# A change to a kernel

A Trainium2 kernel in raw Bass. Each change is traced through the code before it is run; then its result is given, and at the end why.

## The inputs

From the reference program:

~~~python
D_MODEL = 1024
BATCH = 1
SEQ = 256
DEPTH = 2
GRID_W = 64
CTX_LEN = 256
Q_BLOCK = 128
ROPE_BASE = 10000.0
EPS = 1e-6
MLA_HEADS = 8
MLA_NOPE = 64
MLA_ROPE = 32
MLA_QK = MLA_NOPE + MLA_ROPE
MLA_V = 64
MLA_Q_RANK = 384
MLA_KV_RANK = 256
GQA_HEADS = 8
GQA_KV_HEADS = 2
GQA_GROUP = GQA_HEADS // GQA_KV_HEADS
GQA_DIM = 64
FOUR_GROUPS = 4
FOUR_GROUP_DIM = 128
FOUR_WIDTH = FOUR_GROUPS * FOUR_GROUP_DIM
D_FF = 2816
CONV_W = 3
N_BRANCH = 3
KV_COLS = MLA_KV_RANK + MLA_ROPE + 2 * GQA_KV_HEADS * GQA_DIM
Q_COLS = MLA_Q_RANK + GQA_HEADS * GQA_DIM
FOUR_START = KV_COLS + Q_COLS
GATE_START = FOUR_START + FOUR_WIDTH
IN_COLS = GATE_START + N_BRANCH * D_MODEL
N_MIXERS = 3
D_HEAD = 64
ROT_DIM = D_HEAD // 4
ROPE_THETA = 500000.0
PLE_DIM = 256
RMS_EPS = 1e-6
NEG_INF = -1e30
N_NORMS = 8
A_PAIRS = ((128, 1), (512, 4), (2048, 16))
A_HEADS = 8
A_BLOCK = 64
B_HEADS = 16
B_KV_HEADS = 4
B_RADIUS = 128
B_BLOCK = 128
C_HEADS = 16
NA_ROWS = 8
NA_COLS = 16
NA_QC = 16
def setup_inputs(seed=0):
    out = dict(first_inputs(seed))
    for name, value in second_inputs(seed + 1).items():
        if name != "x":
            out[name + "_2"] = value
    return out
def setup_inputs(seed=0):
    import zlib
    import numpy as np
    out = dict(_drawn_inputs(seed))
    spreads = {}
    factors = {'g_norm1': 8.0,
     'g_norm2': 5.304,
     'g_cq': 8.0,
     'g_ckv': 8.0,
     'g_qn_mla': 8.0,
     'g_kn_mla': 8.0,
     'g_qn_gqa': 8.0,
     'g_kn_gqa': 8.0,
     'conv_b': 6.952,
     'b_sink_2': 8.0,
     'norm_g_2': 8.0}
    for name, (base, spread) in spreads.items():
        noise = np.random.default_rng([zlib.crc32(name.encode()), seed]).standard_normal(out[name].shape)
        drawn = base * np.exp(spread * noise) if base else spread * noise
        out[name] = __import__('jax').numpy.asarray(drawn.astype(out[name].dtype))
    for name, factor in factors.items():
        out[name] = (out[name] * factor).astype(out[name].dtype)
    return out
~~~

## The kernel

This version passes the check below. Parts that the changes do not touch are left out, as marked.

~~~python
from contextlib import ExitStack
import numpy as np
import concourse.bass as bass
from concourse import mybir
F32 = mybir.dt.float32
F32R = mybir.dt.float32r
ALU = mybir.AluOpType
ACT = mybir.ActivationFunctionType
AX_X = mybir.AxisListType.X
P = 128
T = 256
NT = T // P
D = 1024
KD = D // P
DEPTH = 2
EPS = 1e-6
GRID_W = 64
T_COS = T // 2 + 1
# ... lines 19 to 21 left out
GQA_H, GQA_KV, DH = 8, 2, 64
FG, FD = 4, 128
# ... lines 24 to 29 left out
C_QG = C_CQ + Q_RANK
C_F = C_QG + GQA_H * DH
C_GATE = C_F + FG * FD
IN_SPLITS = [(0, C_KG), (C_KG, C_CQ), (C_CQ, C_QG), (C_QG, C_F), (C_F, C_GATE)]
KV_SPLITS = IN_SPLITS[:2]
# ... lines 35 to 42 left out
SK, SN = 2, 512
# ... lines 44 to 46 left out
PAIRS = 3
CTX, LAT = 0, 1
# ... lines 49 to 55 left out
for _l in range(DEPTH):
# ... lines 57 to 61 left out
for _l in range(DEPTH):
    ROW_PARTS += [(f"kn{_l}", QK), (f"qn{_l}", QK), (f"kg{_l}", DH), (f"qg{_l}", DH)]
ROWS, N_ROWS = offsets(ROW_PARTS)
CONSTS, N_CONSTS = offsets([("ident", P), ("cs", NT * T), ("cd", FD), ("sd", FD),
# ... lines 66 to 72 left out
MODS = {(0, CTX): (0, 4, 8, (0, 1, 4, 8, 11, 14, 17, 19)), (0, LAT): (1, 0, 4, (0, 2, 4, 6)),
        (1, LAT): (1, 4, 8, (0, 2, 4, 6, 8, 10, 12, 14))}
MOD_SLOTS, MOD_W = 4, 32
COUNTS = ("n", "u", "x", "tk", "rq", "rr", "a", "v", "pn", "sa", "sd", "sq", "nt", "ng")
class Stage:
    def __init__(self, kind, counts, before, l=None, s=None, which=None, splits=None, full=None, kc=None, units=None,
                 w=None, conv=None, name=None, heads=None, chunks=None, part=None, j=None, half=None, dup=None, wide=None, blocks=None, pad=None, mod=None):
        self.kind, self.counts = kind, counts
        self.l, self.s, self.which, self.splits, self.full, self.kc, self.units = l, s, which, splits, full, kc, units
        self.w, self.conv, self.name, self.heads, self.chunks, self.part = w, conv, name, heads, chunks, part
        self.j, self.half, self.dup, self.wide, self.blocks, self.pad, self.mod = j, half, dup, wide, blocks, pad, mod
        (self.n, self.u, self.x, self.tk, self.rq, self.rr, self.a, self.v, self.pn, self.sa, self.sd,
         self.sq, self.nt, self.ng) = (before[k] for k in COUNTS)
def plan():
    out = []
    def add(kind, n=0, u=0, x=0, tk=0, rq=0, rr=0, a=0, v=0, pn=0, sa=0, sd=0, sq=0, nt=0, ng=0, **args):
        out.append((kind, dict(n=n, u=u, x=x, tk=tk, rq=rq, rr=rr, a=a, v=v, pn=pn, sa=sa, sd=sd, sq=sq, nt=nt, ng=ng), args))
    def gemm(kind, units, kc, **args):
        add(kind, n=units * len(slot_shapes(kc)), u=units, kc=kc, units=units, **args)
    def attend(name, heads, blocks, s, mod=None):
        used = sum(c["u"] for _, c, _ in out) + 1
        pad = (1 - used) % PAIRS
        add("attn", u=1 + pad, a=heads, tk=heads * blocks * 2 * P // SN, sa=heads // 2, name=name, s=s,
            heads=heads, blocks=blocks, pad=pad, mod=mod)
    add("mod", u=1, mod=(0, 0, 4, ()))
    for l in range(DEPTH):
        for s in (CTX, LAT):
            full = s == LAT or l < DEPTH - 1
            add("norm", rq=2, sq=2, nt=KD, ng=1, s=s, l=l, which="1")
            splits = IN_SPLITS if full else KV_SPLITS
            if not full:
                gemm("in", len(splits), KD, l=l, s=s, splits=splits)
# ... lines 105 to 118 stand in the diff
            if full:
# ... lines 120 to 132 stand in the diff
                gemm("br", 2, 4, l=l, part=0)
                add("four2", u=2, x=2, sd=4)
                gemm("br", 4, 4, l=l, part=1)
                out[-1][1]["rr"] = out[-1][1]["sa"] = 4
                add("gate_rows", u=1, x=1, l=l, s=s, part=2)
                gemm("wo1", 2, KD, s=s, w=("w_o", l))
                out[-1][1]["sq"] = 4
                add("norm", rq=2, nt=KD, ng=1, s=s, l=l, which="2")
                gemm("up", NF // 2, KD, l=l, w=("w_up", l), conv=True)
                out[-1][1]["v"] = NF
                add("gate_rows", u=1, x=1, l=l, s=s, part=5)
                gemm("down", 2, NF, s=s, w=("w_down", l), conv=True)
# ... lines 145 to 148 left out
    def ffn(l, j):
        normed(l, 4 * j, True)
        gemm("up", NF // 2, KD, w=("ffn_wi_2", l, j), conv=False)
        out[-1][1]["v"] = NF
        gemm("down", 2, NF, w=("ffn_wo_2", l, j), conv=False, l=l, j=4 * j + 1, half=0.5)
# ... lines 154 to 156 left out
    for l in range(DEPTH):
        ffn(l, 0)
        normed(l, 2)
        if l == 0:
            gemm("qkv", 3 * A_G * A_H * DH // SN, KD, w=("a_wqkv_2", 0))
            add("rope2", rr=2, heads=2 * A_G * A_H, dup=0)
            add("qkt", tk=A_G * A_H // 2, dup=0)
            attend("a", A_H, A_KEYS // P, LAT)
            gemm("wo2", 2, 4, w=("a_wo_2", 0), l=l, j=3, half=1.0)
        else:
            gemm("qkv", (B_H + 2 * B_KV) * DH // SN, KD, w=("b_wqkv_2", 0))
            add("rope2", rr=2, heads=B_H + B_KV, dup=1)
            add("qkt", tk=B_H // 4 + B_KV // 2, dup=1)
            attend("b", B_H, NT, LAT)
            gemm("wo2", 2, KD, w=("b_wo_2", 0), l=l, j=3, half=1.0)
# ... lines 172 to 175 left out
        gemm("pgate", 2, KD, w=("ple_gate_2", l), l=l, j=7)
        out[-1][1]["pn"] = 1
        gemm("pproj", 2, 2, w=("ple_proj_2", l), l=l, j=7, half=1.0)
        out[-1][1]["sq"] = 4
        gained(l, 7, 1.0)
    stages, before = [], dict.fromkeys(COUNTS, 0)
    for kind, counts, args in out:
        stages.append(Stage(kind, counts, before, **args))
        before = {k: before[k] + counts[k] for k in COUNTS}
# ... lines 185 to 189 left out
def turn_banks(st, s):
    per = st.blocks * 2 * P // SN
    return [st.tk + per * s + j for j in range(per)]
def lo_at(c):
    return 2 * c if c < 4 else c + 4 if c < 8 else 2 * (c - 8) + 1
# ... lines 195 to 199 left out
def loop_shape(st):
    per = len(slot_shapes(st.kc))
    if st.kind not in ("gates", "up", "qkv") or st.units < 2 * PAIRS:
        return 0, 0, st.units
    assert PAIRS * per % RAW == 0 and PAIRS * per % SPLIT == 0
    turns = st.units // PAIRS
    return turns, PAIRS, st.units - turns * PAIRS
def by_residue(st):
    return st.kind == "norm2" and (st.l, st.j) == (0, 2) or st.kind == "qkv" and st.w[0] == "a_wqkv_2"
def rounds(st, j, i, h, ring, lead=0):
    per = len(slot_shapes(st.kc))
    return i * (PAIRS * per // ring) + ((st.n + lead + j * per + h) // ring + 1)
def over_units(eng, st, body, chain=None, steps=0):
# ... lines 213 to 232 left out
def wait_count(eng, sem, value):
    if not isinstance(value, int) or value > 0:
        eng.wait_ge(sem, value)
# ... lines 236 to 250 left out
def build(nc, dram, out):
    with ExitStack() as ctx:
        def sem(name):
            return ctx.enter_context(nc.semaphore(name))
        def sb(name, shape):
            return ctx.enter_context(nc.sbuf_tensor(name, shape, F32))
        raw = sb("raw", [P, RAW, SK, SN])
        resid = [sb("resid_ctx", [P, NT, D]), sb("resid_lat", [P, NT, D])]
        consts = sb("consts", [P, N_CONSTS])
        cols = sb("cols", [P, N_COLS])
        rows = sb("rows", [P, N_ROWS])
        ones = sb("ones", [P, P])
        modT = sb("modT", [P, DEPTH, 6 * KD, 2])
        amul = sb("amul", [P, DEPTH, 2, KD, 2])
        silz = sb("silz", [P, KD, MOD_W])
        ms = sb("ms", [P, 2, 16])
        ssq = sb("ssq", [P, 2, 4])
        rs = sb("rs", [P, 2, 16])
        mhalf = sb("mhalf", [P, 16])
        nmx = sb("nmx", [P, 8])
        den = sb("den", [P, 16])
        rden = sb("rden", [P, 16])
        cbuf = sb("cbuf", [P, 2, 2, T])
        sil = sb("sil", [P, 2, T])
        fprod = sb("fprod", [P, 2, T])
        def region(size, tensors):
            made = []
            for name, offset, shape, dt in tensors:
                with ExitStack() as lay:
                    if offset:
                        lay.enter_context(nc.sbuf_tensor(f"before_{name}", [P, offset], F32))
                    made.append(lay.enter_context(nc.sbuf_tensor(name, shape, dt)))
            sb(f"region_{tensors[0][0]}", [P, size])
            return made
        half = SPLIT * SK * SN
        whi, wlo, modw = region(2 * half, [
            ("whi", 0, [P, SPLIT, SK, SN], F32R), ("wlo", half, [P, SPLIT, SK, SN], F32R),
            ("modw", 0, [P, 2 * MOD_SLOTS, SK, SN], F32)])
        xn, gtB, crT, av, rsB, diag2, junk = region(3 * D, [
            ("xn", 0, [P, NT, D], F32), ("gtB", NT * D, [P, D], F32), ("crT", 0, [P, 2, 5, T], F32R),
            ("av", 0, [P, 2, 2, T], F32), ("rsB", 4 * T, [P, T], F32), ("diag2", 5 * T, [P, NT, P], F32),
            ("junk", 6 * T, [P, 2, T], F32)])
# ... lines 293 to 297 left out
        pp = sb("pp", [P, 3072])
# ... lines 299 to 305 left out
        sizes = [("qkv", NT * W_A), ("qT", 12 * T), ("kT", 12 * T), ("sm", 4 * 513), ("mask", N_MASK + N_ORDER), ("pT", DEPTH * 2 * T)]
        o2, n2 = offsets(sizes)
        (qkv1, qT1, qgT, gT, kT1, kgT, v1, vg, oThi1, oTlo1, fThi1, fTlo1,
         qkvA, qkvB, kdupB, sgate, sgained, qT2, kT2, sm, mask, order, pT, phi, plo, oThi2, oTlo2, fThi2, fTlo2) = region(max(n1, n2), [
# ... lines 310 to 328 left out
             ("b2_sm", o2["sm"], [P, 2, 2, 513], F32),
             ("b2_mask", o2["mask"], [P, NT, A_KEYS + T], F32),
             ("b2_order", o2["mask"] + N_MASK, [P, NT, NT, P], F32),
             ("b2_pT", o2["pT"], [P, DEPTH, 2, T], F32),
             ("b2_phi", 2048, [P, 2, T], F32R),
             ("b2_plo", 2048 + 2 * T, [P, 2, T], F32R),
             ("b2_ohi", 0, [P, KD, T], F32R),
             ("b2_olo", KD * T, [P, KD, T], F32R),
             ("b2_fhi", 0, [P, NF, T], F32R),
             ("b2_flo", NF * T, [P, NF, T], F32R)])
        fourAB = xn.reshape([P, NT * D])[:, :].rearrange("p (g n) -> p g n", g=FG)
        yT = kT1[:, :, T:2 * T]
        diag = {2: pp[:, 2 * KD * P:3 * KD * P], 5: xn[:, 0, :]}
        kdup1 = sil.reshape([P, 2 * T])[:, :].rearrange("p (t k e d) -> p t k e d", t=NT, e=2, d=DH)
        scratch = cbuf.reshape([P, 4 * T])
        osum = scratch[:, :].rearrange("p (z t) -> p z t", z=4)
        squared = xn[:, 0, :]
        modsum = fprod.reshape([P, 2 * T])[:, :]
        def const(name, n):
            return consts[:, CONSTS[name]:CONSTS[name] + n]
        ident = const("ident", P)
        dft_t = const("cs", NT * T).rearrange("p (t n) -> p t n", t=NT)
        rope_tab = {"m": (const("cm", NT * 16), const("sm", NT * 16), 16),
                    "g": (const("cg", NT * 32), const("sg", NT * 32), 32),
                    "2": (const("c2", NT * 8), const("s2", NT * 8), 8),
                    "2a": (const("c2a", NT * 8), const("s2a", NT * 8), 8)}
# ... lines 355 to 357 left out
        G0 = [ctx.enter_context(nc.psum_tensor(f"G{b}", [P, SN], F32)) for b in range(2)]
        S = ctx.enter_context(nc.psum_tensor("S", [P, 4 * SN], F32))
        TB = [ctx.enter_context(nc.psum_tensor(f"TB{b}", [P, SN], F32)) for b in range(2)]
        pairs = [[G0[0][:, :], G0[1][:, :]]] + [[S[:, (2 * z + b) * SN:(2 * z + b + 1) * SN] for b in range(2)] for z in range(2)]
        def acc(st, j, b):
            return pairs[(st.u + j) % PAIRS][b]
# ... lines 364 to 367 left out
        bank_free = [sem("bank0_free"), sem("bank1_free")]
        extra_done = [sem("extra0_done"), sem("extra1_done")]
# ... lines 370 to 396 left out
        four_hi = sem("four_hi")
# ... lines 398 to 444 left out
        def rows_base(st):
            full = st.full if st.kind in ("prep", "ctrans", "heads") else st.s == LAT or st.l < DEPTH - 1
            return 0 if full else C_ASIDE
# ... lines 448 to 460 left out
        def follows_mod(st):
            return st.kind == "gates" and st.part == 1
# ... lines 463 to 469 left out
        def lo_by_pool(st, n0):
            if st.kind in ("wo2", "gates") or st.kind == "down" and not st.conv or st.part is not None and st.kind in ("br", "in") and (st.kind, st.part) != ("br", 1):
                return False
            return n0 % SPLIT == SPLIT - 1
        def turned_banks(st):
            return TB[0][:, :], TB[1][:, :], acc(st, 1, 0), acc(st, 1, 1)
# ... lines 476 to 491 left out
        shared = [st for st in STAGES if st.kind == "prep" and st.full and st.s == LAT]
        def tail(st):
            return {"wo1": 2, "wo2": 2, "down": 0 if st.kind == "down" and inner(st) else 3}.get(st.kind, 0)
        def split_weights(st, j, i, k, on_slot, which=None):
# ... lines 496 to 503 left out
        def over_chunks(eng, st, split, before, between, after, chain=None, steps=0):
# ... lines 505 to 530 left out
        def hi_part(act, n0, n, raw_round, split_round):
# ... lines 532 to 534 left out
            act.copy(whi[:, n0 % SPLIT, z, w], raw[:, n0 % RAW, z, w]).then_inc(hi_done, 1)
# ... lines 536 to 599 left out
        def _(sp):
# ... lines 601 to 636 left out
            sp.dma_start(resid[CTX][:, :, :], dram["ctx"][0].rearrange("(t p) d -> p t d", p=P)).then_inc(ld_ctx, 16)
# ... lines 638 to 690 left out
        def _(pe):
            def mod_unit(st, i):
                g = mod_base[st] + i
                pe.wait_ge(mod_full[g % 2], 16 * MOD_SLOTS * SK * (g // 2 + 1))
                for c in range(SK):
                    for z in range(MOD_SLOTS):
                        mm = pe.matmul(G0[1][z * MOD_W:(z + 1) * MOD_W - 2 * i, :], silz[:, z * SK + c, 2 * i:MOD_W],
                                       modw[:, g % 2 * MOD_SLOTS + z, c, :], start=i == 0 and c == 0,
                                       stop=i == st.mod[2] - 1 and c == SK - 1, skip_group_check=True)
                mm.then_inc(mod_used, 1)
            def mod_fold(st):
                pe.wait_ge(mod_copied, mods.index(st) + 1)
                n = 2 * st.mod[2]
                for q in range(SN // P):
                    mm = pe.matmul(G0[1][:, q * n:(q + 1) * n], modsum[:, q * P:(q + 1) * P], fold[:, MOD_W // 2 - n:],
                                   start=True, stop=True, skip_group_check=True)
                mm.then_inc(mod_folded, 1)
            def turn_rows(st, n):
                pe.wait_ge(diag_done, NT * (st.ng + 1))
                if n == 2:
                    for b in range(2):
                        wait_count(pe, bank_free[b], st.u + 2 - PAIRS)
                for c in range(2):
                    c0 = (2 * n + c) * P
                    for t in range(NT):
                        mm = pe.matmul(turned_banks(st)[n][:, c * T + t * P:c * T + (t + 1) * P], resid[st.s][:, t, c0:c0 + P],
                                       diag2[:, t, :], start=True, stop=True, skip_group_check=True)
                mm.then_inc(turned_done, 2)
            def turn_sum(st):
                wait_count(pe, rows_ready, st.rr - 2 * NT)
                for t in range(NT):
                    for q in (0, 2, 1, 3):
                        mm = pe.matmul(half_turned(st, q)[:, t * P:(t + 1) * P], resid[LAT][:, t, q * P:(q + 1) * P], ident,
                                       start=t == 0 and q < 2, stop=False, is_transpose=True, skip_group_check=True)
                mm.then_inc(old_turned, 1)
                for t in range(NT):
                    pe.wait_ge(factor_diag, NT * seams.index(st) + t + 1)
                    for q in (0, 2, 1, 3):
                        mm = pe.matmul(half_turned(st, q)[:, t * P:(t + 1) * P], seam_rows(st)[:, t, q * P:(q + 1) * P], diag2[:, t, :],
                                       start=False, stop=True, skip_group_check=True)
                        if t == NT - 1 and q >= 2:
                            mm.then_inc(turned_done, 2)
# ... lines 733 to 743 left out
            def turn_by_row(st):
                for b in range(2):
                    wait_count(pe, bank_free[b], st.u + 2 - PAIRS)
                for t in range(NT):
                    pe.wait_ge(diag_done, NT * st.ng + t + 1)
                    for c in range(KD):
                        mm = pe.matmul(turned_banks(st)[c // 2][:, c % 2 * T + t * P:c % 2 * T + (t + 1) * P],
                                       resid[st.s][:, t, c * P:(c + 1) * P], diag2[:, t, :], start=True, stop=True, skip_group_check=True)
                        if t == NT - 1 and c % 2:
                            mm.then_inc(turned_done, 2)
            def product(st, hi, lo, fm, inner_unit=None):
# ... lines 755 to 757 left out
                if st.kind in ("br", "wo2"):
                    heads = before(st, "attn")
                    if branch:
                        spectrum = before(st, "four2")
                elif st.kind == "wo1":
                    merged = before(st, "br")
                def passes(b, j, r, kc, c0, n, first, last, fresh):
                    out_ = acc(st, j, b)
                    if not fm:
                        rows_ = slice(b * P, (b + 1) * P)
                        for c in range(kc):
                            w_hi, w_lo = whi[:, r, c, 0:n], wlo[:, r, c, 0:n]
                            h_hi, h_lo = hi[:, c0 + c, rows_], lo[:, c0 + c, rows_]
                            for z, (x, w) in enumerate(((h_hi, w_hi), (h_hi, w_lo), (h_lo, w_hi))):
# ... lines 772 to 775 left out
                                mm = pe.matmul(out_[:, 0:n], x, w, start=first and c == 0 and z == 0,
                                               stop=last and c == kc - 1 and z == 2, skip_group_check=True)
                        return mm
                    for m in range(2):
                        w0 = m * (SN // 2) + b * P if st.kind == "up" else (2 * b + m) * P
                        for c in range(kc):
# ... lines 782 to 786 left out
                            for z, (w, x) in enumerate(terms):
# ... lines 788 to 791 left out
                                mm = pe.matmul(out_[:, m * T:(m + 1) * T], w, x, start=first and c == 0 and m == 0 and z == 0,
                                               stop=last and c == kc - 1 and z == len(terms) - 1, skip_group_check=True)
                    return mm
                def unit(k, j, i):
                    n = st.splits[k][1] - st.splits[k][0] if st.kind == "in" else 4 * QK if st.kind == "uq" else SN
# ... lines 797 to 799 left out
                    for h, b in order_:
                        kc, r = shapes[h], (st.n + j * per + h) % SPLIT
                        fresh = (k if isinstance(k, int) else j) == 0 and split_by_chunk(st)
                        if b == 0:
# ... lines 804 to 810 left out
                            elif st.kind == "br" and k + branch == 4:
                                pe.wait_ge(opnd_dve, spectrum.sd + 2 * h + 2)
                            elif st.kind == "wo1" and k == 0:
                                pe.wait_ge(opnd_lo, merged.sa + h + 1)
                        if h == 0 and not (st.kind == "br" and st.part == 0):
                            wait_count(pe, bank_free[b], k + (st.u + 1 - PAIRS))
# ... lines 817 to 823 left out
                    if isinstance(k, int) and k == 0 and by_residue(st):
                        pe.wait_ge(rs_ready, st.rq)
                        pe.wait_ge(ld_mask, 48)
                        for to in range(NT):
                            for t in range(NT):
                                mm = pe.matmul(TB[0][:, to:to + 1], order[:, t, to, :], rs[:, t, 1:2], start=t == 0, stop=t == NT - 1)
                        mm.then_inc(order_done, 1)
# ... lines 831 to 834 left out
            def wait_operand(st):
                pe.wait_ge(opnd_lo, st.sa + st.counts["sa"])
                wait_count(pe, opnd_dve, st.sd + st.counts["sd"])
# ... lines 838 to 844 left out
            def attention(st):
                pairs_ = head_pairs(st)
                nb, n = st.blocks, 2 * len(pairs_)
                def scores(s):
# ... lines 849 to 866 left out
                    for both in zip(*parts):
                        for j, (q, k) in enumerate(both):
                            w = k.shape[-1]
                            mm = pe.matmul(S[:, at_[j]:at_[j] + w], q, k, start=True, stop=True, skip_group_check=True)
                            at_[j] += w
                    mm.then_inc(s_done, 1)
# ... lines 873 to 878 left out
                def values(s):
# ... lines 880 to 892 left out
                    for z in range(nb):
                        for j in range(2):
# ... lines 895 to 905 left out
                            mm = pe.matmul(G[j * DH:(j + 1) * DH, rows_q], v, turned_[:, j * nb + z, rows_q],
                                           start=z == 0, stop=z == nb - 1, skip_group_check=True)
                    if t == 1:
                        mm.then_inc(pair_done, 1)
                branches = STAGES[STAGES.index(st) + 1]
                wait_units(pe, bank_free, st.u)
                for s in range(n + VALUE_LAG):
# ... lines 913 to 918 left out
                    if st.mod and s == first_branch(st, n):
                        product(branches, oThi1, oTlo1, True, 0)
# ... lines 921 to 925 left out
            for st in STAGES:
# ... lines 927 to 949 left out
                elif st.kind == "ctrans":
                    pe.wait_ge(rows_ready, st.rr)
                    base = rows_base(st)
                    srcs = [base, base + P] + ([C_CQ + c * P for c in range(Q_RANK // P)] if st.full else [])
                    for n in range(st.counts["tk"]):
                        transposes(st.tk + n, [qkv1[:, t, c0:c0 + P] for c0 in srcs[2 * n:2 * n + 2] for t in range(NT)])
                elif st.kind == "ukv":
                    product(st, crT[:, 0], crT[:, 1], False)
                elif st.kind == "uq":
                    product(st, crT[:, 0, KV_RANK // P:], crT[:, 1, KV_RANK // P:], False)
                elif st.kind == "gqat":
                    transposes(st.tk, [kdup1[:, t, g].rearrange("p e d -> p (e d)") for g in range(GQA_KV) for t in range(NT)])
                    for n in range(1, st.counts["tk"]):
                        c0 = C_QG + (n - 1) * 2 * P
# ... lines 964 to 974 stand in the diff
                        b = g % 2
                        wait_count(pe, bank_free[b], st.u + g // 2 + 1 - PAIRS)
                        pe.matmul(acc(st, g // 2, b)[:, 0:T_COS], const("cd", FD), fourAB[:, g, 0:T_COS], start=True, stop=True,
                                  skip_group_check=True)
                        pe.matmul(acc(st, g // 2, b)[:, T_COS:T], const("sd", FD), fourAB[:, g, T_COS:T], start=True, stop=True,
                                  skip_group_check=True).then_inc(extra_done[b], 1)
                elif st.kind == "mlat":
                    pe.wait_ge(rows_ready, st.rr)
                    for n in range(st.counts["tk"]):
                        src = kcat if n < 4 else qcat
                        h0 = 2 * (n % 4)
                        transposes(st.tk + n, [src[:, t, h * QK:(h + 1) * QK] for h in (h0, h0 + 1) for t in range(NT)], QK)
                    wait_transposed(pe, tr_free, st.tk + st.counts["tk"])
                elif st.kind == "qkt":
                    pe.wait_ge(rows_ready, st.rr)
# ... lines 990 to 996 left out
                    for n in range(st.counts["tk"]):
                        transposes(st.tk + n, blks[4 * n:4 * n + 4])
                    wait_transposed(pe, tr_free, st.tk + st.counts["tk"])
                elif st.kind == "attn":
                    attention(st)
                elif st.kind == "br":
                    if st.part == 0 and first_branch(before(st, "attn"), MLA_H + GQA_H) is not None:
                        product(st, oThi1, oTlo1, True, 1)
                    else:
                        product(st, oThi1, oTlo1, True)
                elif st.kind == "gate_rows":
                    pe.wait_ge(gate_diag, gates.index(st) + 1)
                    for b in range(2):
                        wait_count(pe, bank_free[b], st.u + 1 - PAIRS)
                        pe.matmul(acc(st, 0, b), ones[:, :], diag[st.part][:, b * SN:(b + 1) * SN], start=True, stop=True)\
                          .then_inc(extra_done[b], 1)
# ... lines 1013 to 1022 left out
        def _(act):
# ... lines 1024 to 1053 left out
            def hi_operand(st, c0, c1):
                act.copy(operand(st)[0][:, c0:c1, :], unsplit[:, c0:c1, :]).then_inc(opnd_hi, 1)
            def evac(q, parts):
                act.wait_ge(tr_done[0], q // 2 + 1)
                for src, dst, scale, bias in parts:
                    if scale is None:
                        ins = act.copy(dst, src)
# ... lines 1061 to 1084 left out
            for st in STAGES:
# ... lines 1086 to 1121 left out
                elif st.kind == "in":
                    def rows_in(k, j, i):
                        c0, c1 = st.splits[k]
                        bank(st, 0, k)
                        base = rows_base(st)
                        act.copy(qkv1[:, 0, base + c0:base + c1], acc(st, j, 0)[:, 0:c1 - c0]).then_inc(bank_free[0], 1)
# ... lines 1128 to 1132 left out
                elif st.kind == "gates":
                    prep = before(st, "prep")
                    if prep in shared and st.part == 0:
                        for t in range(NT):
                            for z, (c0, n) in enumerate(((0, KV_RANK), (C_CQ, Q_RANK))):
                                if t or z:
                                    act.wait_ge(rows_squared, 4 * shared.index(prep) + 2 * t + z)
                                act.activation(squared[:, 0:n], qkv1[:, t, c0:c0 + n], ACT.Square, scale=n ** -0.5,
                                               accum_out=ms[:, t, z:z + 1]).then_inc(rows_squared, 1)
                    def scaled_rows(prep):
                        for t in range(NT):
                            act.wait_ge(rs_ready, prep.rq + t + 1)
                            act.copy(vg[:, prep.s * NT + t], qkv1[:, t, C_VG:C_CQ].rearrange("p (k d) -> p k d", d=DH))
                            for z, (c0, n) in enumerate(((0, KV_RANK), (C_CQ, Q_RANK))):
                                c = slice(c0, c0 + n)
                                ins = act.activation(qkv1[:, t, c], qkv1[:, t, c], ACT.Copy, scale=rs[:, t, z:z + 1])
                            ins.then_inc(rows_scaled, 1)
                    def sigmoids(k, j, i):
                        if k == 1 and prep in shared and st.part == 0:
                            scaled_rows(prep)
                        for b in range(2):
                            bank(st, b, k)
                            act.activation(gT[:, at((st.part * st.units + k) * 4 + 2 * b, 2), :], acc(st, j, b).rearrange("p (m t) -> p m t", m=2),
                                           ACT.Sigmoid).then_inc(bank_free[b], 1)
                    units(st, sigmoids)
                elif st.kind == "ukv":
                    def kv_rows(k, j, i):
                        bank(st, 0, k)
                        split_kv(act.copy, st, k, 0).then_inc(bank_free[0], 1)
                    units(st, kv_rows)
                elif st.kind == "uq":
                    def q_rows(k, j, i):
                        bank(st, 0, k)
# ... lines 1166 to 1174 stand in the diff
                        act.copy(fourAB[:, g, T:], acc(st, g // 2, g % 2)[:, 0:T]).then_inc(bank_free[g % 2], 1)
                    for g in range(FG):
                        act.wait_ge(four_sums, 3 * (FG * fours.index(st) + g + 1))
                        act.copy(oThi1[:, 8 + g, :], fourAB[:, g, 0:T]).then_inc(four_hi, 1)
                elif st.kind == "attn":
                    pairs_ = head_pairs(st)
                    width, n = st.blocks * P, 2 * len(pairs_)
                    scale = 1.0 if st.name == "own" else DH ** -0.5
                    hi = operand(st)[0]
                    pair0 = st.a // 2
                    def spread(p):
                        act.wait_ge(pair_done, pair0 + p + 1)
                        act.copy(osum[:, 2 + p % 2, :], value_bank(st, p)[:, T:2 * T]).then_inc(rden_spread, 1)
                    def sums_hi(p):
                        act.wait_ge(pair_free, pair0 + p + 1)
                        act.copy(hi[:, pairs_[p][2], :], osum[:, p % 2, :]).then_inc(opnd_hi, 1)
# ... lines 1191 to 1227 left out
                elif st.kind == "gate_rows":
                    act.wait_ge(extra_done[0], st.x + 1)
                    act.copy(gtB[:, 0:SN], acc(st, 0, 0)).then_inc(bank_free[0], 1)
                elif st.kind == "up" and st.conv:
                    def middle(k, j, i):
                        for b in range(2):
# ... lines 1234 to 1236 left out
                            for a in range(2):
                                n = k * 2 + (b + a * NF)
                                ins = act.activation(cbuf[:, b, a, :], acc(st, j, b)[:, a * T:(a + 1) * T], ACT.Identity,
# ... lines 1240 to 1245 left out
                    def silu_and_hi(k, j, i):
                        silu(k, 1)
                        for b in range(2):
                            act.wait_ge(ffn_done, k * 2 + (st.v + b + 3))
                            act.copy(fThi1[:, at(k * 2 + b), :].rearrange("p a t -> p (a t)"), fprod[:, b, :]).then_inc(fhi_done, 1)
                    over_chunks(act, st, lambda k, j, i, which: split_weights(st, j, i, k, lambda *slot: hi_part(act, *slot), which),
                                middle, lambda k, j, i: silu(k, 0), silu_and_hi)
                elif st.kind == "up":
                    def chunk2(k, j, i):
                        if isinstance(k, int) and k == 0:
                            act.wait_ge(rsum_done, wides.index(st) + 1)
                            act.copy(rsB[:, :], TB[0][:, 0:T]).then_inc(rsb_ready, 1)
# ... lines 1258 to 1260 left out
                        for b in range(2):
                            act.wait_ge(ffn_done, k * 2 + (st.v + b + 3))
                            act.copy(fThi2[:, at(k * 2 + b), :].rearrange("p a t -> p (a t)"), fprod[:, b, :]).then_inc(fhi_done, 1)
                    units(st, chunk2)
                elif st.kind == "qkv":
                    rows_out = qkvA if st.w[0] == "a_wqkv_2" else qkvB
                    w = 2 if by_residue(st) else 1
                    def rows0(k, j, i):
                        if isinstance(k, int) and k == 0 and by_residue(st):
                            act.wait_ge(order_done, 1)
                            act.copy(rs[:, :, 2], TB[0][:, 0:NT]).then_inc(rsa_ready, 1)
                            act.wait_ge(rsa_ready, 1)
                        bank(st, 0, k)
                        act.activation(rows_out[:, 0, at(k * SN, SN)], acc(st, j, 0), ACT.Copy, scale=rs[:, 0, w:w + 1])\
# ... lines 1275 to 1277 left out
                elif st.kind == "wo2" or st.kind == "down" and not st.conv:
                    def squares(k, b):
# ... lines 1280 to 1282 left out
                        act.activation(scratch[:, b * SN:(b + 1) * SN], acc(st, k, b), ACT.Square,
                                       scale=D ** -0.5 / st.half, accum_out=ssq[:, b, k:k + 1]).then_inc(sq_done, 1)
                    split_and_square(st, squares, 2 if st.kind == "down" else 1)
                elif st.kind == "pgate":
                    def gate_out(k, j, i):
                        for b in range(2):
                            bank(st, b, k)
                            act.activation(sgate[:, b, k * SN:(k + 1) * SN], acc(st, j, b), ACT.Sigmoid, scale=rs[:, b, 1:2])\
# ... lines 1291 to 1319 left out
                elif st.counts["n"]:
                    units(st)
                    if st.kind == "br" and st.part:
# ... lines 1323 to 1326 left out
        def _(dve):
# ... lines 1328 to 1468 left out
            def times_gain(st, k, b):
                c = slice(k * SN, (k + 1) * SN)
                dve.tensor_tensor(ybuf[:, b, c], acc(st, k, b), gtB[:, c], ALU.mult).then_inc(bank_free[b], 1)
            def gated(st, k, b):
                tmp = scratch[:, b * SN:(b + 1) * SN]
                bank(st, b, k)
                dve.tensor_tensor(tmp, acc(st, k, b), gtB[:, at(k * SN, SN)], ALU.mult).then_inc(bank_free[b], 1)
# ... lines 1476 to 1520 left out
            for l in range(DEPTH):
# ... lines 1522 to 1545 left out
            for st in STAGES:
# ... lines 1547 to 1616 left out
                elif st.kind == "in":
                    def rows_in(k, j, i):
                        c0, c1 = st.splits[k]
                        bank(st, 1, k)
                        base = rows_base(st)
                        dve.tensor_copy(qkv1[:, 1, base + c0:base + c1], acc(st, j, 1)[:, 0:c1 - c0]).then_inc(bank_free[1], 1)
# ... lines 1623 to 1625 left out
                    if st.part in (0, 2):
                        work = prep_rows(before(st, "prep")) if st.part == 0 else head_rows(before(st, "heads"))
# ... lines 1628 to 1643 left out
                elif st.kind == "uq":
                    def q_rows(k, j, i):
                        bank(st, 1, k)
                        dve.tensor_copy(qcat[:, 1, k * 4 * QK:(k + 1) * 4 * QK], acc(st, j, 1)[:, 0:4 * QK]).then_inc(bank_free[1], 1)
                    units(st, q_rows)
                elif st.kind == "gates":
                    rows_work = head_rows(before(st, "heads")) if st.part else prep_rows(before(st, "prep"))
                    def lo_and_rows(n0, *slot):
                        lo_part(dve, n0, *slot)
                        next(rows_work, None)
                    over_units(dve, st, lambda k, j, i: split_weights(st, j, i, k, lo_and_rows))
# ... lines 1655 to 1663 stand in the diff
                        even, odd, whole = fourAB[:, g, T:T + T_COS], fourAB[:, g, T + T_COS:], fourAB[:, g, 0:T]
                        dve.tensor_tensor(whole[:, 1:T_COS - 1], even[:, 1:T_COS - 1], odd, ALU.subtract).then_inc(four_sums, 1)
                        dve.tensor_tensor(whole[:, T_COS:], even[:, T_COS - 2:0:-1], odd[:, ::-1], ALU.add).then_inc(four_sums, 1)
                        dve.tensor_copy(whole[:, 0:T_COS:T_COS - 1], even[:, 0:T_COS:T_COS - 1]).then_inc(four_sums, 1)
                    for g in range(FG):
                        dve.wait_ge(four_hi, FG * fours.index(st) + g + 1)
                        dve.tensor_tensor(oTlo1[:, lo_at(8 + g), :], fourAB[:, g, 0:T], oThi1[:, 8 + g, :].bitcast(F32),
                                          ALU.subtract).then_inc(opnd_dve, 1)
                elif st.kind == "rope2":
                    rows2 = qkvB if st.dup else qkvA
                    wait_units(dve, bank_free, st.u)
                    for t in range(NT):
                        x3 = rows2[:, t, 0:st.heads * DH].rearrange("p (h d) -> p h d", h=st.heads)[:, :, 0:ROT]
                        rope(x3, x3, "2" if st.dup else "2a", t, st.heads, pp[:, 0:1536], pp[:, 1536:3072])
                        if st.dup:
                            k3 = rows2[:, t, B_H * DH:(B_H + B_KV) * DH].rearrange("p (h d) -> p h d", h=B_KV)
                            for e in range(2):
# ... lines 1681 to 1746 left out
                elif st.kind == "br":
                    if st.part:
                        gate_matrix(gates[[z.u > st.u for z in gates].index(True)])
                    def merge(n, j, i):
                        k = n + 2 * st.part
                        for b in range(2):
                            bank(st, b, n)
                            m = (k % 2) * 4 + 2 * b
                            src = acc(st, j, b).rearrange("p (m t) -> p m t", m=2)
# ... lines 1756 to 1770 left out
                    if st.part:
                        dve.wait_ge(rows_ready, st.rr + 4)
                elif st.kind == "gate_rows":
                    dve.wait_ge(extra_done[1], st.x + 1)
                    dve.tensor_copy(gtB[:, SN:D], acc(st, 0, 1)).then_inc(bank_free[1], 1)
# ... lines 1776 to 1795 left out
                elif st.kind == "up" and st.conv:
                    gate_matrix(gates[[z.u > st.u for z in gates].index(True)])
                    def taps(k, j, b):
                        v = k * 2 + (st.v + b)
                        def tap(a, w):
# ... lines 1801 to 1804 left out
                            return dve.scalar_tensor_tensor(
                                cbuf[:, b, a, o], acc(st, j, b)[:, a * T + s_.start:a * T + s_.stop],
# ... lines 1807 to 1823 left out
                elif st.kind == "up":
                    def times(k, j, i):
                        if isinstance(k, int) and k == 0:
                            dve.wait_ge(rsb_ready, wides.index(st) + 1)
                        for b in range(2):
                            bank(st, b, k)
                            dve.tensor_tensor(av[:, b], acc(st, j, b).rearrange("p (a t) -> p a t", a=2),
# ... lines 1831 to 1876 left out
                elif st.kind == "pproj":
                    def embed(k, j, i):
                        for b in range(2):
                            bank(st, b, k)
                            c = slice(k * SN, (k + 1) * SN)
                            dve.tensor_tensor(ybuf[:, b, c], acc(st, j, b), sgate[:, b, c], ALU.mult).then_inc(embedded, 1)
                        for b in range(2):
                            c = slice(k * SN, (k + 1) * SN)
                            dve.tensor_tensor(sgained[:, b, c], acc(st, j, b), sgained[:, b, c], ALU.mult).then_inc(bank_free[b], 1)
# ... lines 1886 to 1907 left out
        def _(pool):
# ... lines 1909 to 1913 left out
            for st in STAGES:
                if st is first2:
# ... lines 1916 to 1919 left out
                    pool.dma_start(pT[:, :, :, :], dram["pT"].rearrange("p (l c t) -> p l c t", l=DEPTH, c=2)).then_inc(ld_mask, 16)
# ... lines 1921 to 1958 left out
                if st.kind == "attn":
                    for p, (_, _, c) in enumerate(head_pairs(st)):
                        hi, lo_ = operand(st)
                        pool.wait_ge(opnd_hi, st.sa + p + 1)
                        minus(lo_[:, lo_at(c) if st.name == "own" else c, :], osum[:, p % 2, :], hi[:, c, :]).then_inc(opnd_lo, 1)
# ... lines 1964 to 1977 left out
def tables():
# ... lines 1979 to 1984 left out
    cd, sd = dft(FD)
# ... lines 1986 to 2040 left out
~~~

## The check

Each version is built for the chip and then run in the instruction-level simulator with its race detector on. The run must end, and the outputs must be finite and agree with the reference within bounds. A version can fail by a data race, a semaphore race, a deadlock, NaN or inf, wrong values, a read of memory that it has not written, or a refusal by the build. The simulator fills memory that was never written with NaN and refuses most reads of bytes that still belong to an earlier tile.

## Change 1, to the kernel above

~~~diff
--- before.py
+++ after.py
@@ -105,14 +105,13 @@
                 continue
             if l == DEPTH - 1:
                 add("prep", rq=2, rr=2, l=l, s=CTX, full=False)
-                gemm("in", 2, KD, l=l, s=s, splits=splits[:2], part=0)
+                gemm("in", 3, KD, l=l, s=s, splits=splits[:3], part=0)
                 add("ctrans", tk=1, sa=1, l=l, full=False)
-                gemm("in", 1, KD, l=l, s=s, splits=splits[2:3], part=1)
+                gemm("in", 1, KD, l=l, s=s, splits=splits[3:4], part=1)
                 add("gqat", tk=1, s=CTX, full=False)
                 gemm("ukv", 2, 2, l=l, s=CTX)
                 add("heads", rq=2, rr=2, l=l, s=CTX, full=False)
-                gemm("in", 2, KD, l=l, s=s, splits=splits[3:], part=2)
-                add("mlat", tk=4, s=CTX, full=False)
+                gemm("in", 1, KD, l=l, s=s, splits=splits[4:], part=2)
             else:
                 gemm("in", len(splits), KD, l=l, s=s, splits=splits)
             add("prep", rq=2, rr=2, l=l, s=s, full=full)
@@ -120,13 +119,19 @@
                 gemm("gates", 3 * D // SN // 2, KD, l=l, part=0)
             add("ctrans", tk=3 if full else 1, sa=2 if full else 1, sd=1 if full else 0, l=l, full=full)
             add("gqat", tk=3 if full else 1, s=s, full=full)
+            if l == DEPTH - 1 and full:
+                add("mlat", tk=4, s=CTX, full=False)
+            elif full:
+                add("four1", u=1, x=1, part=0)
             gemm("ukv", 2, 2, l=l, s=s)
             if full:
                 gemm("uq", 2, 3, l=l)
             add("heads", rq=2, rr=2, l=l, s=s, full=full)
             if full:
                 gemm("gates", 3 * D // SN // 2, KD, l=l, part=1)
-                add("four1", u=2, x=2)
+                if l == DEPTH - 1:
+                    add("four1", u=1, x=1, part=0)
+                add("four1", u=1, x=1, part=1)
             add("mlat", tk=8 if full else 4, s=s, full=full)
             if full:
                 attend("own", MLA_H + GQA_H, 2 if s == CTX else 4, s, mod=MODS[l, s])
@@ -964,11 +969,11 @@
                         transposes(st.tk + n, [qkv1[:, t, c:c + P] for c in (c0, c0 + P) for t in range(NT)])
                     wait_operand(before(st, "ctrans"))
                 elif st.kind == "four1":
-                    for g in range(FG):
-                        b, c0 = g % 2, C_F + g * FD
-                        wait_count(pe, bank_free[b], st.u + g // 2 + 1 - PAIRS)
+                    for b in range(2):
+                        c0 = C_F + (2 * st.part + b) * FD
+                        wait_count(pe, bank_free[b], st.u + 1 - PAIRS)
                         for t in range(NT):
-                            mm = pe.matmul(acc(st, g // 2, b)[:, 0:T], qkv1[:, t, c0:c0 + FD], dft_t[:, t, :], start=t == 0, stop=t == NT - 1)
+                            mm = pe.matmul(acc(st, 0, b)[:, 0:T], qkv1[:, t, c0:c0 + FD], dft_t[:, t, :], start=t == 0, stop=t == NT - 1)
                         mm.then_inc(extra_done[b], 1)
                 elif st.kind == "four2":
                     for g in range(FG):
@@ -1166,9 +1171,8 @@
                         act.copy(qcat[:, 0, k * 4 * QK:(k + 1) * 4 * QK], acc(st, j, 0)[:, 0:4 * QK]).then_inc(bank_free[0], 1)
                     units(st, q_rows)
                 elif st.kind == "four1":
-                    for g in (0, 2):
-                        act.wait_ge(extra_done[0], st.x + g // 2 + 1)
-                        act.copy(fourAB[:, g, 0:T], acc(st, g // 2, 0)[:, 0:T]).then_inc(bank_free[0], 1)
+                    act.wait_ge(extra_done[0], st.x + 1)
+                    act.copy(fourAB[:, 2 * st.part, 0:T], acc(st, 0, 0)[:, 0:T]).then_inc(bank_free[0], 1)
                 elif st.kind == "four2":
                     for g in range(FG):
                         act.wait_ge(extra_done[g % 2], st.x + g // 2 + 1)
@@ -1655,9 +1659,8 @@
                     for _ in rows_work:
                         pass
                 elif st.kind == "four1":
-                    for g in (1, 3):
-                        dve.wait_ge(extra_done[1], st.x + g // 2 + 1)
-                        dve.tensor_copy(fourAB[:, g, 0:T], acc(st, g // 2, 1)[:, 0:T]).then_inc(bank_free[1], 1)
+                    dve.wait_ge(extra_done[1], st.x + 1)
+                    dve.tensor_copy(fourAB[:, 2 * st.part + 1, 0:T], acc(st, 0, 1)[:, 0:T]).then_inc(bank_free[1], 1)
                 elif st.kind == "four2":
                     for g in range(FG):
                         dve.wait_ge(bank_free[g % 2], st.u + g // 2 + 1)
~~~

### Trace

1. The diff, hunk by hunk.
 - Plan, layer 1 CTX: the LAT "in" units are regrouped as `splits[:3]`, `splits[3:4]`, `splits[4:]`, and the CTX "mlat" leaves this place. Touches `qkv1` columns, the weight slots, and the u, n and tk counts.
 - Plan, full streams: layer 1 LAT gets the CTX "mlat" after "gqat". Layer 0 (both streams) gets "four1" part 0 there, before "ukv". After gates part 1 come four1 part 0 (layer 1 only) and part 1 (both layers). Touches `kT1`, `fourAB`, TB banks, and the accumulator pairs.
 - PE four1: two groups per stage, `acc(st, 0, b)`, columns from `C_F + (2 * st.part + b) * FD`, `extra_done[b]`.
 - ACT four1: one copy to `fourAB[:, 2 * st.part, 0:T]`, `bank_free[0]`.
 - DVE four1: one copy to `fourAB[:, 2 * st.part + 1, 0:T]`, `bank_free[1]`.

2. LAT unit grouping. The five splits are still covered once: 3+1+1 against 2+1+2. In columns: KV_COLS is 256+32+256=544, so C_CQ=544; C_QG=544+384=928; C_F=928+512=1440; C_GATE=1952. Part 0 now writes 0..928 before the CTX "ctrans", part 1 writes 928..1440 after it, and part 2 writes 1440..1952 after "heads".
 Can these overwrite the CTX rows set aside at `C_ASIDE`? That constant is left out. If the 544 aside columns end at C_GATE they start at 1408. Part 0 stays below them, and part 1 touches only 1408..1440, inside the latent columns that `srcs = [base, base + P]` transposes in ctrans. That placement fits the regrouping, but the constant is not printed, so the question stays open.

3. Counts of four1. Before, one stage had u=2, x=2; now two stages have u=1, x=1. For a stage with st.x=X, PE increments `extra_done[b]` once to X+1, and ACT and DVE wait for `st.x + 1`. The next part has st.x=X+1 and waits X+2. Each `bank_free[b]` rises once per stage, matching u=1. The total per stream stays 2, so the later `attend` padding sees the same total. The four2 waits on `st.x + g // 2 + 1` also keep their base. No deadlock arises from these counts.

4. PSUM in four1. Pair (st.u)%3 is reused after `wait_count(pe, bank_free[b], st.u + 1 - PAIRS)`. The unit three earlier, number u-3, leaves bank_free at u-2, which is exactly this value. The start/stop pair per bank is closed (t=0 starts, t=1 stops). Inserted before ukv, part 0 takes pair u, and ukv takes u+1 and u+2. The banks are ordered.

5. Source of part 0. It reads `qkv1[:, t, C_F ...]`, columns 1440..1696, for groups 0 and 1. In layer 0 `gemm("in", len(splits), ...)` fills all five splits before prep. PE runs ctrans, with its wait on `rows_ready`, and gqat first. The source is present.

6. Destination of part 0 in layer 0. `fourAB = xn.reshape([P, NT * D])[:, :].rearrange("p (g n) -> p g n", g=FG)` gives group g the floats 512g..512g+511 of the region. The copies take 0:T:
 - group 0, ACT: floats 0..255;
 - group 1, DVE: floats 512..767.
 The same region holds `("crT", 0, [P, 2, 5, T], F32R)`: element (z, c, t) is at 1280z+256c+t. So group 0 lands on crT[:, 0, 0], and group 1 on crT[:, 0, 2].
 Is crT still needed at that moment?

7. Readers of crT. "ukv" is `product(st, crT[:, 0], crT[:, 1], False)` with kc=2: hi chunks 0 and 1, floats 0..511. "uq" is `product(st, crT[:, 0, KV_RANK // P:], ...)`: chunks 2, 3, 4, floats 512..1279. The plan of layer 0 is now ctrans, gqat, four1 part 0, ukv, uq. Between ctrans and these readers nothing prints a rewrite of crT. The old four1 stood after uq and gates part 1, when crT was finished. The overlap is therefore real: the spectrum of groups 0 and 1 goes over the high halves of the first latent chunk and of the first query chunk.

8. Ordered or racing? First the accesses before the write. In gqat PE has `wait_operand(before(st, "ctrans"))`, which waits for `opnd_lo` and `opnd_dve` of ctrans, so the low halves are already taken from the high ones. Then come the four1 matmuls, `extra_done`, and the copies. The write follows all ctrans work.

9. Then the accesses after it. The bank wait of ukv does not do it: ukv k=0 has st.u = four1.u+1, waits `k + (st.u + 1 - PAIRS)` = four1.u-1, and the four1 release is only four1.u+1. Does another wait order it? ACT issues the four1 copy and then enters ukv. There its share includes splitting uq's weights, `act.copy(whi[...]...).then_inc(hi_done, 1)`. `tail(st)` names only wo1, wo2 and down as stages with a special tail. PE needs that weight half for the uq matmul. The Trainium skill's PSUM page states that the ScalarE and VectorE queues are strict FIFO, and the kernel relies on a later increment covering earlier copies (`scaled_rows` increments only on its last activation). The actual PE wait on the split weights is among the left-out lines. So this split does not order the ACT overwrite before the ukv read, but if the overwrite comes first, ukv reads spectrum values.

10. The same for group 1. DVE copies into floats 512..767, then takes part in ukv by splitting low weights except slots where `n0 % SPLIT == SPLIT - 1`. Ukv has two one-slot units, so with SPLIT at least 2 at least one low part split there is DVE's, after its four1 copy, but it is uq's. Uq comes later on PE, so crT chunk 2 is likely overwritten before it is read. Again finite, initialised bytes, in the wrong role.

11. Size of the damage. The latent high half chunk 0 holds 128 of 256 latent channels for all 256 tokens, and the query high chunk holds 128 of 384. Both are replaced by sums of FFT products while the low halves still belong to the old data. Keys, values and queries of MLA in layer 0 are wrong for both streams. CTX keys and values also feed LAT attention. No printed line restores them.

12. Layer 1. Four1 part 0 stands after uq and gates part 1, so crT is finished, as before. Between part 0 and part 1 nothing else runs. This place closes.

13. CTX "mlat" moved into the LAT section. It reads `kcat` for n<4 after the LAT ctrans and gqat, and `add("mlat", ...)` precedes the LAT ukv, which rewrites `kcat`. The PE branch ends with `wait_transposed(pe, tr_free, st.tk + st.counts["tk"])`, so the transposes are out before PE starts ukv. `st.rr` is larger there because the LAT prep came between, so the wait is stronger. Whether an evacuation looks up its stream through a helper is left out.

14. Also open: fourAB groups 0 and 1 now live across "heads" in layer 0, while `squared = xn[:, 0, :]` covers floats 0..1023. The body of `head_rows` is left out, so this gives no verdict.

15. Ranking. The certain fault, first met in layer 0 CTX, is that four1 part 0 overwrites crT[:, 0, 0] and crT[:, 0, 2] ahead of ukv and uq. The overwrite most likely comes first, which yields finite wrong values. The second possibility is a race report, if the left-out waits do not cover the copies. The forecast is wrong values.

Verdict before the run: it gives wrong values (chance of passing: 4 in 100).

### Result

The version read memory that it had not written, or went out of bounds.

~~~text
RuntimeError: Attempt to read data for sbuf tensor crT (id: 34) accessed memory that's potentially conflicting with
  - xn (line 287, 
~~~

## Trying a fix

Steps 6 to 8 found this fault. The cut message names `crT` as the tensor read and `xn`, line 287, as the conflict: layer 0's early `four1` copies reach `crT` through `fourAB`, a view of `xn`, before `ukv` and `uq`. Part 0 must follow both readers and `heads`.

~~~diff
--- before.py
+++ after.py
@@ -122,6 +122,4 @@
             if l == DEPTH - 1 and full:
                 add("mlat", tk=4, s=CTX, full=False)
-            elif full:
-                add("four1", u=1, x=1, part=0)
             gemm("ukv", 2, 2, l=l, s=s)
             if full:
@@ -130,6 +128,5 @@
             if full:
                 gemm("gates", 3 * D // SN // 2, KD, l=l, part=1)
-                if l == DEPTH - 1:
-                    add("four1", u=1, x=1, part=0)
+                add("four1", u=1, x=1, part=0)
                 add("four1", u=1, x=1, part=1)
             add("mlat", tk=8 if full else 4, s=s, full=full)
~~~

Both parts now stand after gates part 1 in each full stream, where the single stage stood, so `crT` and any `squared` scratch are finished. The totals of u and x stay 2. The run stopped in layer 0, so layer 1 is untested: the regrouped `in` units might overwrite aside rows that `heads` work still reads, and the moved CTX `mlat` rests on left-out evacuations. A pass is more likely than not. Chance of passing: 70 in 100.

The patched version passed the check.

The pass confirms that moving layer 0's part 0 behind gates part 1 removes the refused read. It also passes with the regrouped units and the moved `mlat`, though neither was run alone; no chip ran it. The patch cures the fault but gives up the early place of part 0. "Part 0 must follow both readers and `heads`" holds only while it writes `fourAB`, and the `heads` part guesses at left-out lines.

## Why change 1 failed

The rule comes from the check's description: the simulator refuses most reads of bytes that still belong to an earlier tile. A write through one name takes the shared bytes, and most reads of them under the other name are then refused, whatever values they hold.

Before the change the single `four1` stage stood after `uq` and gates part 1. Its copies came when both readers of `crT` were done, and that place protected them.

A chip would be harmed too: by the code's layout the bytes are physically shared, so the matmuls would multiply spectrum values (not run).

The trace in hindsight. Steps 6 to 8 hold and decide the case. Step 15 and the verdict went wrong in turning them into an outcome: from "finite, initialised bytes, in the wrong role" they forecast wrong values, and step 15 names only a race report as the alternative. It was assumed that the simulator lets a read through once the bytes hold some value. The check's text says that it "refuses most reads of bytes that still belong to an earlier tile", and the printed lines write under one name and read under another. That ends the run before any output is compared.

Step 14 left open whether groups 0 and 1 can live across "heads" while `squared` covers floats 0..1023. The runs do not settle it: the patched version writes both groups after "heads", where the old stage stood.

The patched version keeps the "mlat" of step 13 in its new place and passes.

To carry over. When a stage moves earlier and writes through an overlaid buffer, work out which names still have reads pending on those floats. If the checker tracks ownership by tensor, forecast a refused read before wrong values.
